# A change to a kernel

A Trainium2 kernel in raw Bass. Each change is traced through the code before it is run; then its result is given, and at the end why.

## The inputs

From the reference program:

~~~python
D_MODEL = 1024
BATCH = 1
SEQ = 256
DEPTH = 2
CTX_LEN = 256
GRID_W = 64
N_HEADS = 8
N_KV_HEADS = 2
HEAD_DIM = 64
ATTN_W = N_HEADS * HEAD_DIM
KV_W = N_KV_HEADS * HEAD_DIM
CONV_W = D_MODEL - ATTN_W
MIX_W = ATTN_W + CONV_W
IN_W = ATTN_W + 2 * KV_W + 2 * CONV_W
CONV_K = 31
D_FF = 2816
N_EXPERTS = 8
TOP_K = 2
Q_BLOCK = 128
ROPE_THETA = 10000.0
EPS = 1e-6
kernel_name = "hybrid_attn_conformer_moe_prefix_dit"
_drawn_inputs = setup_inputs
def setup_inputs(seed: int = 0) -> dict:
    key = jax.random.key(seed)
    ks = jax.random.split(key, 32)
    f32 = jnp.float32
    n_dense = (DEPTH + 1) // 2
    n_moe = DEPTH // 2
    def nrm(k, shape, scale):
        return jax.random.normal(k, shape, f32) * scale
    return dict(
        x=nrm(ks[0], (BATCH, SEQ, D_MODEL), 1.0),
        c=nrm(ks[1], (BATCH, D_MODEL), 1.0),
        ctx=nrm(ks[2], (BATCH, CTX_LEN, D_MODEL), 1.0),
        c_ctx=nrm(ks[3], (D_MODEL,), 1.0),
        w_ada=nrm(ks[4], (DEPTH, D_MODEL, 6 * D_MODEL), D_MODEL ** -0.5),
        b_ada=nrm(ks[5], (DEPTH, 6 * D_MODEL), 0.01),
        norm1_g=1.0 + nrm(ks[6], (DEPTH, D_MODEL), 0.01),
        w_in=nrm(ks[7], (DEPTH, D_MODEL, IN_W), D_MODEL ** -0.5),
        q_norm_g=1.0 + nrm(ks[8], (DEPTH, HEAD_DIM), 0.01),
        k_norm_g=1.0 + nrm(ks[9], (DEPTH, HEAD_DIM), 0.01),
        dw_w=nrm(ks[10], (DEPTH, CONV_K, CONV_W), CONV_K ** -0.5),
        dw_b=nrm(ks[11], (DEPTH, CONV_W), 0.01),
        conv_ln_g=1.0 + nrm(ks[12], (DEPTH, CONV_W), 0.01),
        conv_ln_b=nrm(ks[13], (DEPTH, CONV_W), 0.01),
        w_out=nrm(ks[14], (DEPTH, MIX_W, D_MODEL), MIX_W ** -0.5),
        norm2_g=1.0 + nrm(ks[15], (DEPTH, D_MODEL), 0.01),
        ffn_w1=nrm(ks[16], (n_dense, D_MODEL, D_FF), D_MODEL ** -0.5),
        ffn_w3=nrm(ks[17], (n_dense, D_MODEL, D_FF), D_MODEL ** -0.5),
        ffn_w2=nrm(ks[18], (n_dense, D_FF, D_MODEL), D_FF ** -0.5),
        router_w=nrm(ks[19], (n_moe, D_MODEL, N_EXPERTS), D_MODEL ** -0.5),
        router_b=nrm(ks[20], (n_moe, N_EXPERTS), 0.01),
        exp_w1=nrm(ks[21], (n_moe, N_EXPERTS, D_MODEL, D_FF), D_MODEL ** -0.5),
        exp_w3=nrm(ks[22], (n_moe, N_EXPERTS, D_MODEL, D_FF), D_MODEL ** -0.5),
        exp_w2=nrm(ks[23], (n_moe, N_EXPERTS, D_FF, D_MODEL), D_FF ** -0.5),
        final_g=1.0 + nrm(ks[24], (D_MODEL,), 0.01),
    )
def setup_inputs(seed=0):
    import zlib
    import numpy as np
    out = dict(_drawn_inputs(seed))
    spreads = {}
    factors = {'norm1_g': 8.0,
     'q_norm_g': 8.0,
     'k_norm_g': 8.0,
     'dw_b': 8.0,
     'conv_ln_g': 4.259,
     'conv_ln_b': 5.171,
     'router_b': 30.343,
     'final_g': 32.361,
     'norm2_g': 3.202}
    for name, (base, spread) in spreads.items():
        noise = np.random.default_rng([zlib.crc32(name.encode()), seed]).standard_normal(out[name].shape)
        drawn = base * np.exp(spread * noise) if base else spread * noise
        out[name] = __import__('jax').numpy.asarray(drawn.astype(out[name].dtype))
    for name, factor in factors.items():
        out[name] = (out[name] * factor).astype(out[name].dtype)
    return out
~~~

## The kernel

This version passes the check below. Parts that the changes do not touch are left out, as marked.

~~~python
from contextlib import ExitStack
import concourse.bass as bass
from concourse import mybir
ALU = mybir.AluOpType
ACT = mybir.ActivationFunctionType
F32 = mybir.dt.float32
F32R = mybir.dt.float32r
AX = mybir.AxisListType.X
P = 128
D = 1024
KT = D // P
S = 256
# ... lines 13 to 21 left out
NE = 8
EPS = 1e-6
C = 128
ROUNDS = -(-S // C)
BIG = 1000.0
# ... lines 27 to 40 left out
HIS = 5
CH = 6
TILES = [4, 4, 4, 4, 4, 2]
# ... lines 44 to 64 left out
H_UNIT, Y_UNIT, UNITS = unit_numbers()
CONSTS = ["ident", "mean_d", "mean_head", "mean_conv", "rot", "halves", "before", "ones"]
COS = len(CONSTS) * P
SIN = COS + S
IOTA = SIN + S
REV = IOTA + ROUNDS * C
NCONST = REV + NE
def backbone(nc, t, out):
    with ExitStack() as ctx:
        def sb(name, cols, rows=P):
            return ctx.enter_context(nc.sbuf_tensor(name, [rows, cols], F32))
        def sem(name):
            return ctx.enter_context(nc.semaphore(name))
# ... lines 78 to 84 left out
        xT = sb("xT", KT * TT)
        hT_base = nc.sbuf_base
        hT = sb("hT", KT * TT)
        hT_r = view("hT_halves", KT * TT, hT_base, 0)
        scr_base = nc.sbuf_base
        scr = sb("scratch", 8192)
        scr_r = view("scratch_halves", 8192, scr_base, 0)
        con = sb("constants", NCONST)
        vec1 = sb("vec1", 120)
# ... lines 94 to 100 left out
        rw = sb("router_w", KT * NE)
        rb = sb("router_b", NE)
        att = sb("softmax_stats", 4 * 32)
        rt = sb("router_state", 2 * 80)
        posm = sb("slot_of_token", 2 * NE)
        comb = sb("gate_of_token", 2 * NE)
        gate_col = sb("gate_of_slot", 2)
        small = sb("mask_of_token", 2 * NE)
        eps = sb("eps", 1)
        spare = sb("spare", 8)
        most = ctx.enter_context(nc.sbuf_tensor("most_tokens_of_an_expert", [P, 1], mybir.dt.int32))
        bank = [ctx.enter_context(nc.psum_tensor(f"bank{i}", [P, 512], F32)) for i in range(8)]
        xv = xT[:, :].rearrange("p (c t) -> p c t", c=KT)
        hv = hT[:, :].rearrange("p (c t) -> p c t", c=KT)
        xtok = hT[:, :].rearrange("p (n d) -> p n d", n=4)
        def const(name):
            i = CONSTS.index(name) * P
            return con[:, i:i + P]
        ident = const("ident")
# ... lines 120 to 127 left out
        assert o + 1792 + 4 * P <= 8192
        acc = [ring[:, TAIL + i * 512:TAIL + (i + 1) * 512] for i in range(NC)]
        tmpB = [ring[:, TAIL + 2048 + i * 512:TAIL + 2560 + i * 512] for i in range(2)]
# ... lines 131 to 139 stand in the diff
        xg_hi = [hT_r[:, i * 2048:i * 2048 + 1024].rearrange("p (k t) -> p k t", k=KT) for i in range(2)]
        xg_lo = [hT_r[:, i * 2048 + 1024:i * 2048 + 2048].rearrange("p (k t) -> p k t", k=KT) for i in range(2)]
        xT_r = view("xT_halves", KT * TT, xT_base, 0)
        sel = [xT[:, i * TT + S:(i + 1) * TT].rearrange("p (n t) -> p n t", n=2) for i in range(2)]
        selT = [xT_r[0:C, (2 + i) * TT + S:(3 + i) * TT] for i in range(2)]
# ... lines 145 to 148 left out
        def lo_unit(v):
# ... lines 150 to 156 stand in the diff
        mods = [mod[:, l * 96:(l + 1) * 96].rearrange("p (m v) -> p m v", v=2) for l in range(2)]
        gains = [[gain[:, (2 * l + i) * 16:(2 * l + i + 1) * 16].rearrange("p (m v) -> p m v", v=2)
# ... lines 159 to 171 left out
        L = [{n: sem(f"{n}_{l}") for n in names} | once for l in range(2)]
        const_in, rows_in, x_in, vec_in = sem("const_in"), sem("rows_in"), sem("x_in"), sem("vec_in")
        vec_mm, vec_ready, xt_mm, xt_ready, silu_ready = (
            sem("vec_mm"), sem("vec_ready"), sem("xt_mm"), sem("xt_ready"), sem("silu_ready"))
        f_mm, f_silu, a_ready, y_mm, x2 = sem("f_mm"), sem("f_silu"), sem("a_ready"), sem("y_mm"), sem("x2")
        hi_ready, lo_ready, y_part = sem("hi_ready"), sem("lo_ready"), sem("y_part")
# ... lines 178 to 191 stand in the diff
        dve_chain = sem("dve_chain")
        most_ready = sem("most_ready")
        eps_ready = sem("eps_ready")
# ... lines 195 to 197 left out
        def slot(n, k, w, at=0, halves=False):
# ... lines 199 to 246 left out
        last = {}
# ... lines 248 to 282 left out
        def tap_order(l):
# ... lines 284 to 287 left out
            done, steps = [0] * NC, []
# ... lines 289 to 293 left out
            assert all(d in (0, TAPS) for d in done)
            return steps
        TAP_STEPS = [4 * TAPS, 3 * TAPS]
# ... lines 297 to 315 stand in the diff
            sp.dma_start(rows[0:48, 0:P], t["b_ada"][0].rearrange("(a p) -> a p", p=P)).then_inc(rows_in, 16)
            sp.dma_start(rows[48:96, 0:P], t["b_ada"][1].rearrange("(a p) -> a p", p=P)).then_inc(rows_in, 16)
            sp.dma_start(rows[96:104, 0:P], t["c"].rearrange("b (a p) -> (b a) p", p=P)).then_inc(rows_in, 16)
            sp.dma_start(rows[104:112, 0:P], t["c_ctx"].rearrange("(a p) -> a p", p=P)).then_inc(rows_in, 16)
            sp.dma_start(rows[112:120, 0:P], t["final_g"].rearrange("(a p) -> a p", p=P)).then_inc(rows_in, 16)
# ... lines 321 to 339 left out
            def expert_weights(r):
# ... lines 341 to 357 left out
                for g in range(NG):
                    first(g)
# ... lines 360 to 370 stand in the diff
            pe.wait_ge(const_in, 16)
            pe.wait_ge(rows_in, 16 * 12)
            pe.transpose(bank[7][:, 0:120], rows[0:120, 0:P], ident[0:120, 0:120])
# ... lines 374 to 402 left out
            def norm_stat(sq, src, k, T):
                pe.wait_ge(sq, k + 1)
                for b in range(T // P):
                    i = mm(bank[4][32 * b:32 * b + 32, 0:P], const("mean_d")[:, 0:32], src[:, k, b * P:(b + 1) * P],
                           start=(k == 0), stop=(k == KT - 1))
                if k == KT - 1:
                    i.then_inc(norm_mm, 1)
            def norm_broadcast(number, T, ps=bank[5]):
                pe.wait_ge(norm_inv, number)
                for b in range(T // P):
                    i = mm(ps[:, b * P:(b + 1) * P], ident[0:T // 4, 32 * b:32 * b + 1].to_broadcast([T // 4, P]),
                           rstd[0:T // 4, 0:P], start=True, stop=True)
                i.then_inc(norm_spread, 1)
            for l in range(2):
# ... lines 417 to 466 left out
                for i_ in range(7):
                    if i_ < 5:
                        j = QK_ORDER[i_]
                        T = TQ if j < 4 else TT
# ... lines 471 to 610 left out
                    out_tile(j, range(NC, KT)).then_inc(m["wo_mm"], 1)
# ... lines 612 to 614 left out
                    out_tile(j, range(KT)).then_inc(m["wo_mm"], 1)
# ... lines 616 to 623 left out
                if l == 0:
# ... lines 625 to 668 left out
                    for d in range(KT):
                        second_row(NF - 1, d).then_inc(y_mm, 1)
                        if d < 4:
# ... lines 672 to 726 stand in the diff
                    pe.wait_ge(a_tok, NG * r + g + 1)
                    for q in range(TILES[g % CH]):
                        i = pe.transpose(bank[6][:, q * C:(q + 1) * C], act_tok[:, q * P:(q + 1) * P], ident)
                    i.then_inc(a_mm, 1)
                def unit_first(g, m, part):
# ... lines 732 to 736 left out
                    ps = bank[2 * (g % 2) + m][0:C, 0:TILES[j] * P]
                    pe.wait_ge(unit_lo, v + 1)
                    for q in range(kk):
# ... lines 740 to 742 left out
                        i = mm(ps, xg_hi[e % 2][:, k, :], lo[:, q, :], start=False, stop=(k == KT - 1))
                    i.then_inc(unit_done, 1)
                def second(g):
# ... lines 746 to 755 stand in the diff
                        pe.wait_ge(unit_lo, v + 1)
                        for i_ in range(2):
                            q = 2 * part + i_
                            a, z = j == 0 and q == 0, j == CH - 1 and q == 1
                            for d in range(2):
                                ps = bank[4 + d][0:C, :]
                                cols = slice(d * 512, (d + 1) * 512)
                                mm(ps, aT_hi[:, q, :], hi[:, i_, cols], start=a, stop=False)
# ... lines 764 to 772 stand in the diff
                        for part in range(halves(j)):
# ... lines 774 to 787 stand in the diff
                                gather(e + 1, r, 1)
                            if e < NE - 1 and at == (4, 0):
                                slots_of_tokens(e + 1, r)
                            unit_first(g, m, part)
                    if g:
# ... lines 793 to 810 stand in the diff
            act.dma_start(xtok[:, 0:2, :], t["x"][0].rearrange("(n p) d -> p n d", p=P)).then_inc(x_in, 16)
# ... lines 812 to 821 left out
            def root_table(i):
                f(spare[0:1, i:i + 1], eps[0:1, 0:1], ACT.Sqrt)
            def norm_root(number, T, done, ps=bank[4]):
                act.wait_ge(norm_mm, number)
                f(rstd[0:T // 4, 0:P], ps[0:T // 4, 0:P], ACT.Sqrt, bias=eps[0:T // 4, 0:1]).then_inc(done, 1)
# ... lines 827 to 833 left out
            def modulation_rows(l, b):
# ... lines 835 to 838 left out
                f(mrow[turn % 2], bank[6][:, :], ACT.Copy).then_inc(mod_row, 1)
            for c in range(KT):
# ... lines 841 to 847 stand in the diff
                        i = f(h, h, ACT.Identity, bias=mods[l][:, 24 * which + c, sg:sg + 1],
                              scale=gains[l][which][:, c, sg:sg + 1])
# ... lines 850 to 867 left out
            def split_hi(v, end=UNITS):
                if v < end:
                    if v >= HIS:
                        act.wait_ge(unit_done, v - HIS + 1)
                    act.wait_ge(unit_in[v % RAW], 16 * (v // RAW + 1))
                    f(hi_unit(v), raw_unit(v), ACT.Copy).then_inc(unit_hi, 1)
            for l in range(2):
# ... lines 875 to 902 left out
                for st in range(6):
                    if st < 5:
                        T = TQ if QK_ORDER[st] < 4 else TT
# ... lines 906 to 964 left out
                for c in range(NC):
                    act.wait_ge(m["ln_scaled"], c + 1)
                    f(hv[:, NC + c, 0:TQ], acc[c][:, 0:TQ], ACT.Silu,
                      bias=vec2[:, 48 + 4 * l + c:49 + 4 * l + c],
                      scale=vec2[:, 40 + 4 * l + c:41 + 4 * l + c]).then_inc(m["mix_ready"], 1)
# ... lines 970 to 974 left out
                for c in range(KT):
                    act.wait_ge(m["x1"], ns * (c + 1))
                    f(sq2[:, c, 0:TQ], xv[:, c, 0:TQ], ACT.Square).then_inc(m["sq2"], 1)
# ... lines 978 to 980 left out
                act.wait_ge(m["ln_scaled"], NC)
# ... lines 982 to 987 stand in the diff
                        if n == NF - 1:
# ... lines 989 to 998 left out
                        second_halves(n)
# ... lines 1000 to 1012 stand in the diff
                    f(selT[e % 2], bank[7][0:C, 0:S], ACT.Copy)
                    f(gate_col[:, e % 2:e % 2 + 1], bank[7][0:C, S:S + 1], ACT.Copy).then_inc(misc_free, 1)
                def gated(g):
                    act.wait_ge(unit_done, UNITS * r + H_UNIT[g, 1, 0])
                    n = TILES[g % CH] * P
                    f(act_tok[:, 0:n], bank[2 * (g % 2)][0:C, 0:n], ACT.Silu).then_inc(a_silu, 1)
                def turned(g):
                    act.wait_ge(a_mm, NG * r + g + 1)
# ... lines 1021 to 1047 stand in the diff
                                gathered(e + 1, 0)
                            if e < NE - 1 and at == (3, 3):
# ... lines 1050 to 1052 left out
                            split_hi(UNITS * r + H_UNIT[g, m, part] + HIS - 1, UNITS * (r + 1))
                    if g:
# ... lines 1055 to 1071 stand in the diff
            def link(ins):
                chain[0] += 1
                ins.then_inc(dve_chain, 1)
                dve.wait_ge(dve_chain, chain[0])
            ts, tt, stt = dve.tensor_scalar, dve.tensor_tensor, dve.scalar_tensor_tensor
# ... lines 1077 to 1083 left out
            def norm_invert(number, T):
                dve.reciprocal(rstd[0:T // 4, 0:P], rstd[0:T // 4, 0:P]).then_inc(norm_inv, 1)
                dve.wait_ge(norm_spread, number)
            def scale(c, T, done):
# ... lines 1088 to 1120 left out
            for l in range(2):
# ... lines 1122 to 1176 left out
                for st in range(6):
                    if st < 5:
                        j = QK_ORDER[st]
                        T = TQ if j < 4 else TT
# ... lines 1181 to 1185 left out
                    if at >= 0:
                        j = QK_ORDER[at]
                        T = TQ if j < 4 else TT
# ... lines 1189 to 1244 left out
                dve.wait_ge(m["x1"], ns * KT)
                dve.wait_ge(m["root"], 8)
                norm_invert(3 * l + 3, TQ)
# ... lines 1248 to 1253 stand in the diff
                if l == 0:
# ... lines 1255 to 1269 left out
                    for c in range(KT):
                        dve.wait_ge(y_mm, c + 1)
# ... lines 1272 to 1319 stand in the diff
                        dve.wait_ge(misc_mm, gather_step(e - 2, r) + 3 if e >= 2 else gather_step(NE - 2 + e, r - 1) + 3)
                    iota = con[:, IOTA + r * C:IOTA + (r + 1) * C]
                    for n in range(2):
                        i = ts(sel[e % 2][:, n, :], iota, pv[:, e, n:n + 1], None, ALU.is_equal)
                    i.then_inc(sel_ready, 1)
# ... lines 1325 to 1331 stand in the diff
                    dve.wait_ge(unit_done, UNITS * r + H_UNIT[g, 1, halves(g % CH) - 1] + 1)
                    n = TILES[g % CH] * P
                    tt(act_tok[:, 0:n], act_tok[:, 0:n], bank[2 * (g % 2) + 1][0:C, 0:n], ALU.mult).then_inc(a_tok, 1)
                def turned(g):
                    dve.wait_ge(a_thi, NG * r + g + 1)
# ... lines 1337 to 1358 stand in the diff
                        for part in range(halves(j)):
                            at = (j, m * halves(j) + part)
# ... lines 1361 to 1373 stand in the diff
                                gathered(e + 1, 0)
                            if e < NE - 1 and at == (3, 3):
                                gathered(e + 1, 1)
                            split_lo(UNITS * r + H_UNIT[g, m, part] + HIS - 2, UNITS * (r + 1))
# ... lines 1378 to 1402 stand in the diff
    m = {
        "ident": np.eye(P),
# ... lines 1405 to 1417 left out
    cols = [np.asarray(m[n], np.float32) for n in CONSTS]
# ... lines 1419 to 1421 left out
    return np.ascontiguousarray(np.concatenate(cols, axis=1), dtype=np.float32)
# ... lines 1423 to 1440 left out
~~~

## The check

Each version is built for the chip and then run in the instruction-level simulator with its race detector on. The run must end, and the outputs must be finite and agree with the reference within bounds. A version can fail by a data race, a semaphore race, a deadlock, NaN or inf, wrong values, a read of memory that it has not written, or a refusal by the build. The simulator fills memory that was never written with NaN and refuses most reads of bytes that still belong to an earlier tile.

## Change 1, to the kernel above

~~~diff
--- before.py
+++ after.py
@@ -131,9 +131,12 @@
         aT = [scr[:, i * 512:(i + 1) * 512] for i in range(16)] + \
              [ring[:, TAIL + i * 512:TAIL + (i + 1) * 512] for i in range(6)]
         h2tok = scr[:, 0:2048].rearrange("p (n d) -> p n d", n=2)
-        fT = scr[:, 2048:4096].rearrange("p (c t) -> p c t", c=KT)
+        ftok = scr[:, 2048:4096].rearrange("p (n h d) -> p n h d", n=2, h=2)
+        gate_b = xv[:, 0:4, 0:S]
+        final_b = xv[:, 4:8, 0:S]
         y_hi = scr_r[0:C, 4096:5120]
         y_lo = scr_r[0:C, 5120:6144]
+        y_tok = scr[0:C, 5120:6144]
         act_tok = scr[0:C, 6144:6656]
         aT_hi = scr_r[:, 6656:7168].rearrange("p (q t) -> p q t", q=4)
         aT_lo = scr_r[:, 7168:7680].rearrange("p (q t) -> p q t", q=4)
@@ -150,7 +153,6 @@
             return lo_r[v % RAW][:, :]
         def hi_unit(v):
             return hi_r[v % HIS][:, :]
-        otok = xT[:, :].rearrange("p (n d) -> p n d", n=4)
         prob = tmpA + [ring[:, OFF[1] + 4096 + i * 512:OFF[1] + 4608 + i * 512] for i in range(2)]
         probT = tmpB + [ring[:, OFF[1] + 5120 + i * 512:OFF[1] + 5632 + i * 512] for i in range(2)]
         sq2 = scr[:, 0:KT * TT].rearrange("p (c t) -> p c t", c=KT)
@@ -178,14 +180,15 @@
         tok_mm, tok_ready, lg_mm, dm_ready, ed_ready, mask_ready, pos_mm, pos_ready = (
             sem(n) for n in ["tok_mm", "tok_ready", "lg_mm", "dm_ready", "ed_ready", "mask_ready",
                              "pos_mm", "pos_ready"])
+        h2_late, gate_ready, final_in = sem("h2_late"), sem("gate_ready"), sem("final_in")
         unit_in = [sem(f"unit_in_{i}") for i in range(RAW)]
         unit_hi, unit_lo, unit_done = sem("unit_hi"), sem("unit_lo"), sem("unit_done")
         sel_ready, misc_mm, misc_hi, misc_free = (
             sem(n) for n in ["sel_ready", "misc_mm", "misc_hi", "misc_free"])
         a_silu, a_tok, a_mm, a_thi, a_tlo = (sem(n) for n in ["a_silu", "a_tok", "a_mm", "a_thi", "a_tlo"])
-        yh_ready, y_ready = sem("yh_ready"), sem("y_ready")
-        xf, sqf, rootf, outn, ot_mm, ot_ready, stored = (
-            sem(n) for n in ["xf", "sqf", "rootf", "outn", "ot_mm", "ot_ready", "stored"])
+        yt_ready, yh_ready, y_ready = sem("yt_ready"), sem("yh_ready"), sem("y_ready")
+        xf, sqf, sumf, rootf, invf, outn, stored = (
+            sem(n) for n in ["xf", "sqf", "sumf", "rootf", "invf", "outn", "stored"])
         norm_mm, norm_inv, norm_spread = once["norm_mm"], once["norm_inv"], once["norm_spread"]
         mod_mm, mod_row, mod_t, mod_done = sem("mod_mm"), sem("mod_row"), sem("mod_t"), sem("mod_done")
         filled = [sem(f"slot_filled_{s}") for s in range(SLOTS)]
@@ -297,19 +300,28 @@
         TAPS_IN = [1, 5, 5, 5, 5, 5, 5]
         segs = [[0, 1], [0]]
         STEPS = 7 * NE
+        FIRST = 6
         def gather_step(e, r):
-            return STEPS * r + (7 * e - 4 if e else 0)
+            return STEPS * r + (FIRST if e + r else 0) + (7 * e - 4 if e else 0)
         def scatter_step(e, r):
-            return STEPS * r + (7 * e + 6 if e < NE - 1 else STEPS - 4)
+            return STEPS * r + FIRST + (7 * e + 6 if e < NE - 1 else STEPS - 4)
+        def gather_bank(e, half):
+            return 6 if e == 0 and half else 7
+        def scatter_bank(e, pr):
+            return [7, 6, 0, 1][pr] if e == NE - 1 else 7
         pv = posm[:, 0:2 * NE].rearrange("p (e n) -> p e n", n=2)
         cv = comb[:, 0:2 * NE].rearrange("p (e n) -> p e n", n=2)
-        def rounds(eng, body):
+        def rounds(eng, body, end):
+            assert ROUNDS == 2
             body(0)
             eng.wait_ge(most_ready, 1)
             n = eng.value_load(most[0:1, 0:1], min_val=0, max_val=S)
-            for r in range(1, ROUNDS):
-                with eng.If(n > r * C):
-                    body(r)
+            with eng.If(n > C):
+                end(0, False)
+                body(1)
+                end(1, True)
+            with eng.Else():
+                end(0, True)
         block = ctx.enter_context(nc.Block())
         @block.sync
         def _(sp):
@@ -360,11 +372,15 @@
                     if g:
                         second(g - 1)
                 second(NG - 1)
-            rounds(sp, expert_weights)
-            for n in range(2):
-                sp.wait_ge(ot_ready, 2 * n + 2)
-                sp.dma_start(out[0, n * P:(n + 1) * P, :], otok[:, 2 + n, :]).then_inc(stored, 16)
-            sp.wait_ge(stored, 32)
+            def rows_stored(r, last):
+                if last:
+                    for n in range(2):
+                        for half in range(2):
+                            sp.wait_ge(outn, 2 * n + half + 1)
+                            sp.dma_start(out[0, n * P:(n + 1) * P, half * 512:(half + 1) * 512],
+                                         ftok[:, n, half, :]).then_inc(stored, 16)
+            rounds(sp, expert_weights, rows_stored)
+            sp.wait_ge(stored, 64)
         @block.tensor
         def _(pe):
             mm = pe.matmul
@@ -672,55 +688,69 @@
                             second_row(NF - 2, d + 4)
                     for d in range(KT):
                         norm_stat(L[1]["sq1"], hv, d, TT)
-            pe.wait_ge(L[1]["h2_ready"], KT)
+            pe.wait_ge(rows_in, 16 * 12)
+            pe.wait_ge(vec_in, 16 * 10)
+            for k in range(KT):
+                if k < 6:
+                    pe.wait_ge(L[1]["h2_ready"], k + 1)
+                else:
+                    pe.wait_ge(h2_late, k - 5)
+                for n in range(2):
+                    i = mm(bank[4 + 2 * n][:, 0:NE], hv[:, k, n * P:(n + 1) * P],
+                           rw[:, k * NE:(k + 1) * NE], start=(k == 0), stop=(k == KT - 1))
+            i.then_inc(lg_mm, 1)
             for b in range(4):
                 for c in range(4):
                     k = (b % 2) * 4 + c
                     i = pe.transpose(bank[b][:, c * P:(c + 1) * P],
                                      hv[:, k, (b // 2) * P:(b // 2 + 1) * P], ident)
                 i.then_inc(tok_mm, 1)
-            pe.wait_ge(rows_in, 16 * 12)
-            pe.wait_ge(vec_in, 16 * 10)
-            for n in range(2):
-                for k in range(KT):
-                    i = mm(bank[4][:, n * NE:(n + 1) * NE], hv[:, k, n * P:(n + 1) * P],
-                           rw[:, k * NE:(k + 1) * NE], start=(k == 0), stop=(k == KT - 1))
-            i.then_inc(lg_mm, 1)
             pe.wait_ge(mask_ready, 1)
             mask = [small[:, 0:NE], small[:, NE:2 * NE]]
             mm(bank[5][:, 0:NE], const("before"), mask[0], start=True, stop=True)
             mm(bank[5][:, NE:2 * NE], const("before"), mask[1], start=True, stop=False)
-            mm(bank[5][:, NE:2 * NE], const("ones"), mask[0], start=False, stop=True)
+            mm(bank[5][:, NE:2 * NE], const("ones"), mask[0], start=False, stop=True).then_inc(pos_mm, 1)
             mm(bank[5][:, 2 * NE:3 * NE], const("ones"), mask[0], start=True, stop=False)
             mm(bank[5][:, 2 * NE:3 * NE], const("ones"), mask[1], start=False, stop=True).then_inc(pos_mm, 1)
             pe.wait_ge(tok_ready, 4)
             pe.wait_ge(pos_ready, 1)
             def gather(e, r, half):
-                step = gather_step(e, r) + half
                 pe.wait_ge(sel_ready, NE * r + e + 1)
-                pe.wait_ge(misc_free, step)
+                pe.wait_ge(misc_free, gather_step(e, r) + (half if e else 0))
                 for c in range(4):
                     k = half * 4 + c
                     for n in range(2):
-                        i = mm(bank[7][:, c * C:(c + 1) * C], h2tok[:, n, k * P:(k + 1) * P],
+                        i = mm(bank[gather_bank(e, half)][:, c * C:(c + 1) * C], h2tok[:, n, k * P:(k + 1) * P],
                                sel[e % 2][:, n, :], start=(n == 0), stop=(n == 1))
                 i.then_inc(misc_mm, 1)
             def slots_of_tokens(e, r):
                 pe.wait_ge(misc_free, gather_step(e, r) + 2)
+                pe.wait_ge(gate_ready, 1)
                 for n in range(2):
                     pe.transpose(bank[7][0:C, n * P:(n + 1) * P], sel[e % 2][:, n, :], ident)
                 for n in range(2):
                     i = mm(bank[7][0:C, S:S + 1], sel[e % 2][:, n, :], cv[:, e, n:n + 1], start=(n == 0), stop=(n == 1))
                 i.then_inc(misc_mm, 1)
             def scatter(e, r, pr):
-                step = scatter_step(e, r) + pr
-                pe.wait_ge(y_ready, 2 * (NE * r + e + 1))
-                pe.wait_ge(misc_free, step - 1 if e == NE - 1 and pr else step)
-                ps = bank[7 - pr % 2 if e == NE - 1 else 7]
-                for c in range(2):
-                    k = 2 * pr + c
-                    mm(ps[:, c * S:(c + 1) * S], y_hi[:, k * P:(k + 1) * P], selT[e % 2], start=True, stop=False)
-                    i = mm(ps[:, c * S:(c + 1) * S], y_lo[:, k * P:(k + 1) * P], selT[e % 2], start=False, stop=True)
+                half, n = divmod(pr, 2)
+                pe.wait_ge(y_ready, 2 * (NE * r + e) + half + 1)
+                pe.wait_ge(misc_free, scatter_step(e, r) + (pr if e < NE - 1 else 0))
+                ps = bank[scatter_bank(e, pr)][:, :]
+                to = selT[e % 2][:, n * P:(n + 1) * P]
+                mm(ps, to, y_hi[:, half * 512:(half + 1) * 512], start=True, stop=False)
+                mm(ps, to, y_lo[:, half * 512:(half + 1) * 512], start=False, stop=True).then_inc(misc_mm, 1)
+            def residual_rows(pr):
+                half, n = divmod(pr, 2)
+                pe.wait_ge(L[1]["x1"], KT)
+                pe.wait_ge(misc_free, 3 + pr)
+                for c in range(4):
+                    i = pe.transpose(bank[7][:, c * P:(c + 1) * P], xv[:, 4 * half + c, n * P:(n + 1) * P], ident)
+                i.then_inc(misc_mm, 1)
+            def gate_rows(half):
+                pe.wait_ge(misc_free, 7 + half)
+                for c in range(4):
+                    i = mm(bank[7][:, c * P:(c + 1) * P],
+                           mods[1][:, 40 + 4 * half + c, 0:1].to_broadcast([P, P]), ident, start=True, stop=True)
                 i.then_inc(misc_mm, 1)
             def experts(r):
                 def turn(g):
@@ -746,10 +776,12 @@
                     e, j = divmod(g, CH)
                     pe.wait_ge(a_tlo, NG * r + g + 1)
                     if j == 0 and NE * r + e:
-                        pe.wait_ge(y_ready, 2 * (NE * r + e))
+                        pe.wait_ge(yt_ready, 2 * (NE * r + e))
                     for part in range(halves(j)):
-                        if j == 0 and e and part == 0:
-                            scatter(e - 1, r, 1)
+                        if j == 0 and part == 1:
+                            rows_at(e, 1)
+                        if e + r == 0 and j == 1:
+                            gate_rows(part)
                         v = UNITS * r + Y_UNIT[g, part]
                         hi = hi_unit(v).rearrange("p (q n) -> p q n", q=2)
                         lo = lo_unit(v).rearrange("p (q n) -> p q n", q=2)
@@ -764,9 +796,13 @@
                                 mm(ps, aT_lo[:, q, :], hi[:, i_, cols], start=False, stop=False)
                                 i = mm(ps, aT_hi[:, q, :], lo[:, i_, cols], start=False, stop=z)
                         i.then_inc(unit_done, 1)
+                def rows_at(e, pr):
+                    if e:
+                        scatter(e - 1, r, pr)
+                    elif r == 0:
+                        residual_rows(pr)
                 gather(0, r, 0)
                 gather(0, r, 1)
-                slots_of_tokens(0, r)
                 for g in range(NG):
                     e, j = divmod(g, CH)
                     for m in range(2):
@@ -774,14 +810,16 @@
                             at = (j, m * halves(j) + part)
                             if at[1] == 0 and g:
                                 turn(g - 1)
-                            if at == (0, 0):
-                                pe.wait_ge(misc_free, gather_step(e, r) + 2)
-                            if e and at == (1, 2):
-                                scatter(e - 1, r, 0)
-                            if e and at == (2, 0):
-                                scatter(e - 1, r, 2)
-                            if e and at == (2, 2):
-                                scatter(e - 1, r, 3)
+                            if at in [(0, 0), (0, 1)]:
+                                pe.wait_ge(misc_free, gather_step(e, r) + 1 + at[1])
+                            if at == (0, 2) and e == 0:
+                                slots_of_tokens(0, r)
+                            if at == (1, 3):
+                                rows_at(e, 0)
+                            if at == (2, 1):
+                                rows_at(e, 2)
+                            if at == (2, 3):
+                                rows_at(e, 3)
                             if e < NE - 1 and at == (3, 0):
                                 gather(e + 1, r, 0)
                             if e < NE - 1 and at == (3, 2):
@@ -793,18 +831,10 @@
                         second(g - 1)
                 turn(NG - 1)
                 second(NG - 1)
+            def last_scatter(r, last):
                 for pr in range(4):
                     scatter(NE - 1, r, pr)
-            rounds(pe, experts)
-            for k in range(KT):
-                norm_stat(sqf, hv, k, S)
-            norm_broadcast(7, S)
-            pe.wait_ge(outn, KT)
-            for b in range(4):
-                for c in range(4):
-                    k = (b % 2) * 4 + c
-                    i = pe.transpose(bank[b][:, c * P:(c + 1) * P], hv[:, k, (b // 2) * P:(b // 2 + 1) * P], ident)
-                i.then_inc(ot_mm, 1)
+            rounds(pe, experts, last_scatter)
         @block.scalar
         def _(act):
             act.dma_start(con[:, :], t["constants"]).then_inc(const_in, 16)
@@ -841,7 +871,7 @@
                 act.wait_ge(xt_mm, c + 1)
                 f(xv[:, c, :], bank[c % 2][:, :], ACT.Copy).then_inc(xt_ready, 1)
             def shift(m, l, which, done, ready):
-                for c in range(KT):
+                for c in range(6 if which and l else KT):
                     act.wait_ge(m[done], c + 1)
                     for sg in ([0, 1] if which == 0 else segs[l]):
                         h = hv[:, c, sg * S:(sg + 1) * S]
@@ -982,6 +1012,9 @@
                 norm_root(3 * l + 3, TQ, m["root"])
                 if l == 0:
                     act.wait_ge(mod_mm, 4 * 5 + 2)
+                else:
+                    act.wait_ge(m["wo_mm"], KT)
+                    split_hi(3)
                 shift(m, l, 1, "scaled2", "h2_ready")
                 if l == 0:
                     for n in range(NF):
@@ -1000,13 +1033,16 @@
             for b in range(4):
                 act.wait_ge(tok_mm, b + 1)
                 f(scr[:, b * 512:(b + 1) * 512], bank[b][:, :], ACT.Copy).then_inc(tok_ready, 1)
-            for n in range(2):
-                act.wait_ge(dm_ready, n + 1)
-                f(rt[:, 80 * n + 74:80 * n + 75], rt[:, 80 * n + 73:80 * n + 74], ACT.Exp).then_inc(ed_ready, 1)
+            act.wait_ge(dm_ready, 1)
+            f(rt[:, 122:124], rt[:, 120:122], ACT.Exp).then_inc(ed_ready, 1)
+            def rows_out(e, r):
+                for d in range(2):
+                    act.wait_ge(yt_ready, 2 * (NE * r + e) + d + 1)
+                    f(y_hi[:, d * 512:(d + 1) * 512], y_tok[:, d * 512:(d + 1) * 512], ACT.Copy).then_inc(yh_ready, 1)
             def experts(r):
                 def gathered(e, half):
                     act.wait_ge(misc_mm, gather_step(e, r) + half + 1)
-                    f(xg_hi[e % 2][:, 4 * half:4 * half + 4, :], bank[7][:, :].rearrange("p (k t) -> p k t", k=4),
+                    f(xg_hi[e % 2][:, 4 * half:4 * half + 4, :], bank[gather_bank(e, half)][:, :].rearrange("p (k t) -> p k t", k=4),
                       ACT.Copy).then_inc(misc_hi, 1)
                 def slots(e):
                     act.wait_ge(misc_mm, gather_step(e, r) + 3)
@@ -1021,27 +1057,25 @@
                     n = TILES[g % CH]
                     f(aT_hi[:, 0:n, :], bank[6][:, 0:n * C].rearrange("p (q t) -> p q t", q=n),
                       ACT.Copy).then_inc(a_thi, 1)
-                def rows_out(e):
-                    act.wait_ge(unit_done, UNITS * r + Y_UNIT[CH * e + CH - 1, 0] + 1)
-                    if e == 0:
-                        act.wait_ge(misc_free, gather_step(0, r) + 3)
-                    for d in range(2):
-                        f(y_hi[:, d * 512:(d + 1) * 512], bank[4 + d][0:C, :], ACT.Copy,
-                          scale=gate_col[:, e % 2:e % 2 + 1]).then_inc(yh_ready, 1)
-                for v in range(3 if r == 0 else 0, HIS - 1):
+                for v in range(0 if r else HIS - 1, HIS - 1):
                     split_hi(UNITS * r + v, UNITS * (r + 1))
                 gathered(0, 0)
                 gathered(0, 1)
-                slots(0)
                 for g in range(NG):
                     e, j = divmod(g, CH)
                     for m in range(2):
                         for part in range(halves(j)):
                             at = (j, m * halves(j) + part)
-                            if e and at == (1, 0):
-                                rows_out(e - 1)
                             if g and at[1] == 1:
                                 turned(g - 1)
+                            if e and at == (1, 1):
+                                rows_out(e - 1, r)
+                            if e == 0 and at == (0, 2):
+                                slots(0)
+                            if e + r == 0 and at == (3, 0):
+                                act.wait_ge(misc_mm, 7)
+                                act.dma_start(final_b, t["final_g"].rearrange("(a c t) -> a c t", a=1, c=4)
+                                              .to_broadcast([P, 4, S])).then_inc(final_in, 16)
                             if m == 1 and part == 0:
                                 gated(g)
                             if e < NE - 1 and at == (3, 1):
@@ -1055,17 +1089,20 @@
                         for part in range(halves((g - 1) % CH)):
                             split_hi(UNITS * r + Y_UNIT[g - 1, part] + HIS - 1, UNITS * (r + 1))
                 turned(NG - 1)
-                rows_out(NE - 1)
-            rounds(act, experts)
-            root_table(4)
-            for c in range(KT):
-                act.wait_ge(xf, c + 1)
-                f(hv[:, c, 0:S], xv[:, c, 0:S], ACT.Square).then_inc(sqf, 1)
-            norm_root(7, S, rootf)
-            for b in range(4):
-                act.wait_ge(ot_mm, b + 1)
-                f(otok[:, 2 + b // 2, (b % 2) * 512:(b % 2 + 1) * 512], bank[b][:, :],
-                  ACT.Copy).then_inc(ot_ready, 1)
+            def last_rows(r, last):
+                root_table(4 + r)
+                rows_out(NE - 1, r)
+                if last:
+                    for pr in range(4):
+                        half, n = divmod(pr, 2)
+                        act.wait_ge(xf, pr + 1)
+                        f(hT[:, pr * 512:(pr + 1) * 512], ftok[:, n, half, :], ACT.Square,
+                          accum_out=att[:, 2 * n + half:2 * n + half + 1]).then_inc(sqf, 1)
+                    for n in range(2):
+                        act.wait_ge(sumf, n + 1)
+                        f(att[:, 6 + n:7 + n], att[:, 4 + n:5 + n], ACT.Sqrt, bias=eps[:, 0:1],
+                          scale=1 / D).then_inc(rootf, 1)
+            rounds(act, experts, last_rows)
         @block.vector
         def _(dve):
             chain = [0]
@@ -1248,6 +1285,11 @@
                 for c in range(KT + 2):
                     if c < KT:
                         scale(c, TQ, m["scaled2"])
+                    if l == 1 and c >= KT:
+                        dve.wait_ge(m["scaled2"], c - 1)
+                        h = hv[:, c - 2, 0:TQ]
+                        ts(h, h, gains[1][1][:, c - 2, 0:1], mods[1][:, 24 + c - 2, 0:1],
+                           ALU.mult, ALU.add).then_inc(h2_late, 1)
                     if l == 0 and c >= 2:
                         dve.wait_ge(hi_ready, h_count(c - 2))
                         tt(h_lo[c - 2], hv[:, c - 2, :], h_hi[c - 2].bitcast(F32), ALU.subtract).then_inc(lo_ready, 1)
@@ -1272,48 +1314,68 @@
                         for sg in (0, 1):
                             residual(bank[(c + 4) % 8], 0, c, 40, sg, x2)
                     dve.wait_ge(x2, 2 * KT)
-            dve.wait_ge(tok_mm, 4)
-            dve.memset(scr[:, 2048:4096], 0.0)
-            dve.memset(posm[:, :], BIG)
-            link(dve.memset(comb[:, :], 0.0))
-            rev = con[:, REV:REV + NE]
+            def per_token(i):
+                return rt[:, 112 + 2 * i:114 + 2 * i]
+            def spread(a):
+                return a.rearrange("p (n v) -> p n v", v=1).to_broadcast([P, 2, NE])
+            def both(a):
+                return a.rearrange("p (v e) -> p v e", v=1).to_broadcast([P, 2, NE])
+            lg, r1, s1, lg2, r2, s2, t1 = (rt[:, 16 * i:16 * i + 16].rearrange("p (n e) -> p n e", n=2)
+                                           for i in range(7))
+            m1, q1, m2, q2, dm, ed, den, g1, g2 = (per_token(i) for i in range(9))
+            rev = both(con[:, REV:REV + NE])
+            masks = small[:, 0:2 * NE].rearrange("p (n e) -> p n e", n=2)
+            counts = bank[5][:, 0:2 * NE].rearrange("p (n e) -> p n e", n=2)
             dve.wait_ge(lg_mm, 1)
             for n in range(2):
-                b = 80 * n
-                lg, r1, s1, lg2, r2, s2, t1 = (rt[:, b + 8 * i:b + 8 * i + 8] for i in range(7))
-                m1, q1, m2, q2, dm, ed, den, g1, g2 = (rt[:, b + i:b + i + 1] for i in (64, 65, 66, 67, 73, 74, 75, 76, 77))
-                link(tt(lg, bank[4][:, n * NE:(n + 1) * NE], rb[:, :], ALU.add))
-                link(dve.reduce_max(m1, lg, AX))
-                link(stt(out=r1, in0=lg, scalar=m1, in1=rev, op0=ALU.is_equal, op1=ALU.mult))
-                link(dve.reduce_max(q1, r1, AX))
-                link(ts(s1, r1, q1, None, ALU.is_equal))
-                link(stt(out=lg2, in0=s1, scalar=-3e38, in1=lg, op0=ALU.mult, op1=ALU.add))
-                link(dve.reduce_max(m2, lg2, AX))
-                link(stt(out=r2, in0=lg2, scalar=m2, in1=rev, op0=ALU.is_equal, op1=ALU.mult))
-                link(dve.reduce_max(q2, r2, AX))
-                link(ts(s2, r2, q2, None, ALU.is_equal))
-                tt(dm, m2, m1, ALU.subtract).then_inc(dm_ready, 1)
-                i = tt(small[:, n * NE:(n + 1) * NE], s1, s2, ALU.add)
-                if n == 1:
-                    i.then_inc(mask_ready, 1)
-                dve.wait_ge(ed_ready, n + 1)
+                link(tt(lg[:, n, :], bank[4 + 2 * n][:, 0:NE], rb[:, :], ALU.add))
+            link(dve.reduce_max(m1, lg, AX))
+            link(tt(r1, lg, spread(m1), ALU.is_equal))
+            link(tt(r1, r1, rev, ALU.mult))
+            link(dve.reduce_max(q1, r1, AX))
+            link(tt(s1, r1, spread(q1), ALU.is_equal))
+            link(stt(out=lg2, in0=s1, scalar=-3e38, in1=lg, op0=ALU.mult, op1=ALU.add))
+            link(dve.reduce_max(m2, lg2, AX))
+            link(tt(r2, lg2, spread(m2), ALU.is_equal))
+            link(tt(r2, r2, rev, ALU.mult))
+            link(dve.reduce_max(q2, r2, AX))
+            link(tt(s2, r2, spread(q2), ALU.is_equal))
+            tt(masks, s1, s2, ALU.add).then_inc(mask_ready, 1)
+            tt(dm, m2, m1, ALU.subtract).then_inc(dm_ready, 1)
+            dve.wait_ge(mask_ready, 1)
+            link(ts(lg2, masks, -BIG, BIG, ALU.mult, ALU.add))
+            dve.wait_ge(pos_mm, 1)
+            tt(pv.rearrange("p e n -> p n e"), counts, lg2, ALU.add).then_inc(pos_ready, 1)
+            dve.wait_ge(pos_ready, 1)
+            def gates():
+                dve.wait_ge(ed_ready, 1)
                 link(ts(den, ed, 1.0, None, ALU.add))
                 link(dve.reciprocal(g1, den))
                 link(tt(g2, ed, g1, ALU.mult))
-                link(ts(t1, s1, g1, None, ALU.mult))
-                link(stt(out=cv[:, 0:NE, n], in0=s2, scalar=g2, in1=t1, op0=ALU.mult, op1=ALU.add))
-            dve.wait_ge(mask_ready, 1)
-            dve.wait_ge(pos_mm, 1)
-            link(dve.reduce_max(rt[:, 78:79], bank[5][:, 2 * NE:3 * NE], AX))
-            dve.tensor_copy(most[:, :], rt[:, 78:79]).then_inc(most_ready, 1)
-            for n in range(2):
-                far = rt[:, 80 * n:80 * n + 8]
-                link(ts(far, small[:, n * NE:(n + 1) * NE], -BIG, BIG, ALU.mult, ALU.add))
-                i = tt(pv[:, 0:NE, n], bank[5][:, n * NE:(n + 1) * NE], far, ALU.add)
-                if n == 0:
-                    link(i)
-            i.then_inc(pos_ready, 1)
-            dve.wait_ge(pos_ready, 1)
+                link(tt(t1, s1, spread(g1), ALU.mult))
+                link(tt(r2, s2, spread(g2), ALU.mult))
+                tt(cv.rearrange("p e n -> p n e"), r2, t1, ALU.add).then_inc(gate_ready, 1)
+            def fullest():
+                dve.wait_ge(pos_mm, 2)
+                link(dve.reduce_max(den[:, 0:1], bank[5][:, 2 * NE:3 * NE], AX))
+                dve.tensor_copy(most[:, :], den[:, 0:1]).then_inc(most_ready, 1)
+            def rows_scaled(e, r):
+                dve.wait_ge(unit_done, UNITS * r + Y_UNIT[CH * e + CH - 1, 0] + 1)
+                dve.wait_ge(misc_free, gather_step(e, r) + 3)
+                for d in range(2):
+                    stt(out=y_tok[:, d * 512:(d + 1) * 512].rearrange("p (a t) -> p a t", a=2),
+                        in0=bank[4 + d][0:C, :].rearrange("p (a t) -> p a t", a=2), scalar=gate_col[:, e % 2:e % 2 + 1],
+                        in1=gate_b[0:C, 2 * d:2 * d + 2, :], op0=ALU.mult, op1=ALU.mult).then_inc(yt_ready, 1)
+            def rows_rest(e, r):
+                for d in range(2):
+                    dve.wait_ge(yh_ready, 2 * (NE * r + e) + d + 1)
+                    cols = slice(d * 512, (d + 1) * 512)
+                    tt(y_lo[:, cols], y_tok[:, cols], y_hi[:, cols].bitcast(F32), ALU.subtract).then_inc(y_ready, 1)
+            def add(e, r, pr, done):
+                half, n = divmod(pr, 2)
+                dve.wait_ge(misc_mm, scatter_step(e, r) + pr + 1)
+                dst = ftok[:, n, half, :]
+                tt(dst, dst, bank[scatter_bank(e, pr)][:, :], ALU.add).then_inc(done, 1)
             def experts(r):
                 def select(e):
                     if NE * r + e >= 2:
@@ -1325,7 +1387,7 @@
                 def gathered(e, half):
                     dve.wait_ge(misc_hi, 2 * (NE * r + e) + half + 1)
                     ks = slice(4 * half, 4 * half + 4)
-                    tt(xg_lo[e % 2][:, ks, :], bank[7][:, :].rearrange("p (k t) -> p k t", k=4),
+                    tt(xg_lo[e % 2][:, ks, :], bank[gather_bank(e, half)][:, :].rearrange("p (k t) -> p k t", k=4),
                        xg_hi[e % 2][:, ks, :].bitcast(F32), ALU.subtract).then_inc(misc_free, 1)
                 def gated(g):
                     dve.wait_ge(a_silu, NG * r + g + 1)
@@ -1337,22 +1399,26 @@
                     n = TILES[g % CH]
                     tt(aT_lo[:, 0:n, :], bank[6][:, 0:n * C].rearrange("p (q t) -> p q t", q=n),
                        aT_hi[:, 0:n, :].bitcast(F32), ALU.subtract).then_inc(a_tlo, 1)
-                def rows_out(e):
-                    for d in range(2):
-                        dve.wait_ge(yh_ready, 2 * (NE * r + e) + d + 1)
-                        cols = slice(d * 512, (d + 1) * 512)
-                        stt(out=y_lo[:, cols], in0=bank[4 + d][0:C, :], scalar=gate_col[:, e % 2:e % 2 + 1],
-                            in1=y_hi[:, cols].bitcast(F32), op0=ALU.mult, op1=ALU.subtract).then_inc(y_ready, 1)
-                def add(e, pr):
-                    dve.wait_ge(misc_mm, scatter_step(e, r) + pr + 1)
-                    dst = fT[:, 2 * pr:2 * pr + 2, :]
-                    ps = bank[7 - pr % 2 if e == NE - 1 else 7]
-                    tt(dst, dst, ps[:, :].rearrange("p (c t) -> p c t", c=2), ALU.add).then_inc(misc_free, 1)
+                def rows_at(e, pr):
+                    half, n = divmod(pr, 2)
+                    if e:
+                        add(e - 1, r, pr, misc_free)
+                    elif r == 0:
+                        dve.wait_ge(misc_mm, 3 + pr + 1)
+                        dve.tensor_copy(ftok[:, n, half, :], bank[7][:, :]).then_inc(misc_free, 1)
+                def gate_rows(half):
+                    dve.wait_ge(misc_mm, 7 + half + 1)
+                    dve.tensor_copy(gate_b[:, 2 * half:2 * half + 2, :],
+                                    bank[7][:, :].rearrange("p (a t) -> p a t", a=2)).then_inc(misc_free, 1)
                 select(0)
+                if r == 0:
+                    gates()
                 for v in range(3 if r == 0 else 0, HIS - 2):
                     split_lo(UNITS * r + v, UNITS * (r + 1))
                 gathered(0, 0)
                 gathered(0, 1)
+                if r == 0:
+                    fullest()
                 for g in range(NG):
                     e, j = divmod(g, CH)
                     for m in range(2):
@@ -1361,13 +1427,15 @@
                             if g and at[1] == 1:
                                 turned(g - 1)
                             if e and at == (1, 1):
-                                rows_out(e - 1)
-                            if e and at == (1, 3):
-                                add(e - 1, 0)
-                            if e and at == (2, 1):
-                                add(e - 1, 2)
-                            if e and at == (2, 3):
-                                add(e - 1, 3)
+                                rows_scaled(e - 1, r)
+                            if e and at == (1, 2):
+                                rows_rest(e - 1, r)
+                            if at == (2, 0):
+                                rows_at(e, 1)
+                            if at == (2, 2):
+                                rows_at(e, 2)
+                            if e + r == 0 and at == (3, 0):
+                                gate_rows(1)
                             if e < NE - 1 and at == (2, 2):
                                 select(e + 1)
                             if e < NE - 1 and at == (3, 1):
@@ -1378,25 +1446,42 @@
                     gated(g)
                     if g:
                         for part in range(halves((g - 1) % CH)):
-                            if e and j == 1 and part == 1:
-                                add(e - 1, 1)
+                            if j == 1 and part == 0:
+                                rows_at(e, 0)
+                            if j == 2 and part == 0:
+                                rows_at(e, 3)
+                            if e + r == 0 and j == 2 and part == 1:
+                                gate_rows(0)
                             split_lo(UNITS * r + Y_UNIT[g - 1, part] + HIS - 2, UNITS * (r + 1))
                 turned(NG - 1)
-                rows_out(NE - 1)
+            def last_rows(r, last):
+                rows_scaled(NE - 1, r)
+                rows_rest(NE - 1, r)
                 for pr in range(4):
-                    add(NE - 1, pr)
-                dve.wait_ge(misc_free, STEPS * (r + 1))
-            rounds(dve, experts)
-            for c in range(KT):
-                x = xv[:, c, 0:S]
-                stt(out=x, in0=fT[:, c, :], scalar=mods[1][:, 40 + c, 0:1], in1=x,
-                    op0=ALU.mult, op1=ALU.add).then_inc(xf, 1)
-            dve.wait_ge(xf, KT)
-            dve.wait_ge(rootf, 1)
-            norm_invert(7, S)
-            for c in range(KT):
-                stt(out=hv[:, c, 0:S], in0=xv[:, c, 0:S], scalar=vec1[:, 112 + c:113 + c], in1=bank[5][:, 0:S],
-                    op0=ALU.mult, op1=ALU.mult).then_inc(outn, 1)
+                    add(NE - 1, r, pr, xf if last else misc_free)
+                if last:
+                    def sum_of_squares(n):
+                        dve.wait_ge(sqf, 3 + n)
+                        tt(att[:, 4 + n:5 + n], att[:, 2 * n:2 * n + 1], att[:, 2 * n + 1:2 * n + 2],
+                           ALU.add).then_inc(sumf, 1)
+                    def inverse(n):
+                        dve.wait_ge(rootf, n + 1)
+                        dve.reciprocal(att[:, 8 + n:9 + n], att[:, 6 + n:7 + n]).then_inc(invf, 1)
+                    def rows_normalised(n):
+                        dve.wait_ge(invf, n + 1)
+                        for half in range(2):
+                            row = ftok[:, n, half, :].rearrange("p (a t) -> p a t", a=2)
+                            stt(out=row, in0=row, scalar=att[:, 8 + n:9 + n], in1=final_b[:, 2 * half:2 * half + 2, :],
+                                op0=ALU.mult, op1=ALU.mult).then_inc(outn, 1)
+                    sum_of_squares(0)
+                    inverse(0)
+                    sum_of_squares(1)
+                    dve.wait_ge(xf, 4)
+                    dve.wait_ge(final_in, 16)
+                    rows_normalised(0)
+                    inverse(1)
+                    rows_normalised(1)
+            rounds(dve, experts, last_rows)
 def tables():
     import numpy as np
     i = np.arange(P)
~~~

### Trace

1. Hunks in diff order.
 - Views: `fT` becomes `ftok` (same scratch 2048:4096). `gate_b` and `final_b` are cut from `xv[:, 0:8, 0:S]`, and `y_tok` shares the bytes of `y_lo`. `otok` goes.
 - Semaphores: `h2_late`, `gate_ready`, `final_in`, `yt_ready`, `sumf` and `invf` are added; `ot_mm` and `ot_ready` go.
 - `gather_step` and `scatter_step` gain `FIRST = 6`. Bank helpers appear, and `rounds` gains an `end` body under If/Else.
 - SP stores four half rows; its wait becomes 64.
 - PE: logits go to banks 4 and 6 ahead of the transposes; `pos_mm` is incremented twice; residual rows, gate rows and token-major scatters are added; the final norm goes.
 - - ACT: the second shift covers 6 chunks in layer 1; early `split_hi(3)`; one Exp; `rows_out` reads `y_tok`; a `final_g` DMA; last squares and roots.
 - DVE: two late shifts, batched router, `gates`, `fullest`, `rows_scaled`, `rows_rest`, `add`, last normalisation.

2. Late shift. Does the router see all 8 chunks? DVE at c=8 waits `scaled2` >= 7 and shifts chunk 6; at c=9 it waits 8 and shifts chunk 7. PE waits `h2_ready` 1 to 6, then `h2_late` 1 and 2. The counts match, and the transposes follow those waits.

3. Logits. Of two interleaved accumulation groups in one bank and quadrant, the second's `start` would clear the first's bits. They use `bank[4 + 2 * n]`, banks 4 and 6, so each keeps its own zero region. DVE reads both after `lg_mm` >= 1, incremented on the last matmul. PE matmuls complete in program order, so both sums are final. Meanwhile PE transposes into banks 0 to 3 only.

4. Router state. `rt` has 160 columns: seven 16-column arrays end at 112, and nine pairs end at 130. `dm` is 120:122 and `ed` 122:124, matching the Exp's slices. Each dependent DVE pair is linked or has its own wait. `comb` and `posm` lose their memsets, but `cv.rearrange(...)` and `pv.rearrange(...)` cover all 16 columns.

5. Positions, bank 5. PE issues, after `mask_ready`:
 - counts into `bank[5][:, 0:NE]`;
 - two matmuls into `bank[5][:, NE:2 * NE]`, the second with `.then_inc(pos_mm, 1)`;
 - then, with no wait, two matmuls into `bank[5][:, 2 * NE:3 * NE]`, the last incrementing `pos_mm` to 2.
 
 DVE does `dve.wait_ge(pos_mm, 1)` and then `tt(pv..., counts, lg2, ALU.add)`, where `counts = bank[5][:, 0:2 * NE]`. Does anything hold the DVE read until matmuls four and five end, or hold those matmuls until the read ends? `mask_ready` comes before both, and the linked `ts` on `lg2` before the read only. `pos_ready` is waited on by PE only after all five matmuls. `pos_mm` >= 2 is waited on only in `fullest`, much later. So a PE write and a DVE read of one bank, on all four quadrants, are unordered. The columns are disjoint, but the Trainium skill's PSUM page says a TensorE write and a VectorE read on one bank and quadrant collide whichever columns they touch, raise an error and can return wrong data. Before the change the only increment stood on the fifth matmul, so DVE read after every write. This suspicion stays open as a bank conflict.

6. `misc_mm`, r=0. Gathers give 1 and 2, slots 3, residual rows 4 to 7 (at (1,3), `second(0)` part 1, (2,1), (2,3)), gate rows 8 and 9 in `second(1)`. `gather_step(1,0)` = 6+3 = 9, so gather 1 gives 10. `scatter_step(0,0)` = 12 gives 13 to 16, and `gather_step(2,0)` = 16. Last: `gather_step(7,0)` = 51, scatter of expert 6 from 54, of expert 7 from 58 to 62, and `gather_step(0,1)` = 62. In round 1, slots give 65 and `gather_step(1,1)` = 65. `misc_free` rises in step: each increment answers one PE group, with the two open gathers both freed by DVE.

7. Blocking order. PE `residual_rows(1)` needs `misc_free` 4, which DVE gives at the end of g=1 part 0. `gate_rows(1)` needs 8, given at g=2 part 1; the DVE steps before it need group 2's first-layer units and lo splits no later than Y_UNIT[1,0]+3, whose hi slot is freed by units already finished. At e >= 1 the scatters at (1,3), `second` part 1, (2,1), (2,3) face adds at g part 0, (2,0), (2,2) and the next part 0 in the same order. No cycle appears.

8. Bank reuse. `gather(0, r, 1)` writes bank 6: in round 0 the logits were read before `pos_ready`; in round 1 `misc_free` 62 covers the last add. `turn(0)` in bank 6 follows the wait for +2 at (0,1). Last scatters use 7, 6, 0, 1: `a_tlo` frees 6, and `a_tok` for g=46 frees 0 and 1 (g=47 uses 2 and 3).

9. `gate_b` overwrites x after `misc_mm` >= 8, so all four residual transposes have read it. `final_b` is DMAed after `misc_mm` >= 7. `sel` and `selT` lie in columns S to TT, clear of both. The first read of `gate_b` waits for `unit_done` of group 5's second layer, behind `gather(1,0)`'s `misc_free` >= 9.

10. `y_tok` under `y_lo`: `rows_rest` waits `yh_ready`, which follows ACT's read and DVE's own write. Overwriting it for the next expert waits for `unit_done` past that expert's earlier scatters. The banks 4 and 5 restart waits `yt_ready`.

11. Ending. `sqf` >= 3 covers pr 0 and 2 (n=0), and 4 covers n=1. `final_in` 16 precedes the scaling. `outn` runs 1 to 4 in store order, and 4 × 16 = 64. No `link` sits inside the branches, so `dve_chain` cannot diverge.

12. The placement of `hi_unit(3)` against the earlier weights and the `Else` method are not printed, so neither carries the verdict.

13. Weighing. The counts, the aliases and the tail close. What remains is step 5: the early `pos_mm` increment lets DVE read bank 5 while PE may still write it. It sits ahead of the expert rounds, on every execution path. The forecast is a data race reported as a PSUM bank conflict, with the reservation that a check going by bytes alone would see disjoint columns.

Verdict before the run: it fails with a data race (chance of passing: 27 in 100).

### Result

The version failed with a data race.

~~~text
PsumBankConflict: PSUM bank conflict (core 0): DVE READ(bank5) and the earlier PE WRITE(bank5) both use PSUM bank 5, partitions 0-31, and nothing orders them: the earlier instruction is PE instruction #3434 and engine DVE is only synchronized with PE instructions through #3432.
Prior Instruction I-5242 :  PE Matmult out=[dt.float32@bank5_set+16:[[512, 128], [1, 8]]] in=[dt.float32@mask_of_token_set+8:[[16, 128], [1, 8]], dt.float32@constants_set+896:[[1800, 128], [1, 128]]] start_tensor_calc=False stop_tensor_calc=True tile_size=(128, 128) tile_position=(0, 0)  update:S[pos_mm]++1
Current Instruction I-18284 : DVE TensorTensor wait:S[pos_mm]>=1 out=[dt.float32@slot_of_token_set:[[16, 128], [1, 2], [2, 8]]] in=[dt.float32@bank5_set:[[512, 128], [1, 16]], dt.float32@router_state_set+48:[[160, 128], [1, 16]]] op=AluOpType.add  update:S[pos_ready]++1
~~~

## Trying a fix

Step 5 found it: PE #3434 (I-5242, `bank5_set+16`) is the fifth matmul, while `pos_mm` >= 1 covers PE only through #3432. Repair: separate the totals' bank from DVE's `counts`. Bank 4, whose logits are already read, keeps the early `pos_mm` increment useful.

~~~diff
--- before.py
+++ after.py
@@ -711,6 +711,6 @@
             mm(bank[5][:, NE:2 * NE], const("before"), mask[1], start=True, stop=False)
             mm(bank[5][:, NE:2 * NE], const("ones"), mask[0], start=False, stop=True).then_inc(pos_mm, 1)
-            mm(bank[5][:, 2 * NE:3 * NE], const("ones"), mask[0], start=True, stop=False)
-            mm(bank[5][:, 2 * NE:3 * NE], const("ones"), mask[1], start=False, stop=True).then_inc(pos_mm, 1)
+            mm(bank[4][:, 0:NE], const("ones"), mask[0], start=True, stop=False)
+            mm(bank[4][:, 0:NE], const("ones"), mask[1], start=False, stop=True).then_inc(pos_mm, 1)
             pe.wait_ge(tok_ready, 4)
             pe.wait_ge(pos_ready, 1)
@@ -1358,5 +1358,5 @@
             def fullest():
                 dve.wait_ge(pos_mm, 2)
-                link(dve.reduce_max(den[:, 0:1], bank[5][:, 2 * NE:3 * NE], AX))
+                link(dve.reduce_max(den[:, 0:1], bank[4][:, 0:NE], AX))
                 dve.tensor_copy(most[:, :], den[:, 0:1]).then_inc(most_ready, 1)
             def rows_scaled(e, r):
~~~

The late matmuls now write bank 4 while DVE reads `counts` in bank 5. Linked logit reads precede `mask_ready`, so reusing bank 4 is ordered. `fullest` waits for `pos_mm` >= 2, and its linked read precedes the `a_tlo` increment that admits `second(0)` to bank 4. No count or allocation changes. The remaining risk is another fault in the large change, especially in the branches or left-out weight steps, that this early stop hid; passing is still the likelier result. Chance of passing: 74 in 100.

The patched version passed the check.

The pass bears out the move to bank 4, tried as one patch; the patched version was not run on a chip. It cures the fault: the late writes and the read of `counts` now use different banks. It gives up nothing of the change, since the early `pos_mm` increment and its overlap stay and no wait is added. The run does not show how long the two engines overlap.

## Why change 1 failed

The deciding rule, from the Trainium skill's PSUM page, is that two engines may not be in one bank and quadrant at once, whatever columns they touch. Before the change, the single `pos_mm` increment on the last position matmul kept these lines apart. A chip would be exposed too: the same page gives `PSUM_COLLISION`, status 1004, and mostly wrong data for a colliding reader if the accesses overlap in time. This kernel on a chip: not run.

The trace in hindsight. The forecast before the run was right, for the right cause. Step 5 decided it, by placing both `pos_mm` increments among the matmuls and finding no wait between the read and the last two. The result settles the reservation in step 13 about a check "going by bytes alone": the check goes by bank and partitions. Step 12 rested on left-out lines and gave the verdict nothing. The patched version passed, so step 5 hid no second fault that this check finds.

To carry over. When a semaphore increment is moved to an earlier matmul so that a reader can start sooner, check that no later matmul ahead of a wait that orders it after the read writes the same PSUM bank and quadrant, even in other columns.
